# A change to a kernel

A Trainium2 kernel in Tile. Each change is traced through the code before it is run; then its result is given, and at the end why.

## The inputs

From the reference program:

~~~python
D_MODEL = 1024
BATCH = 1
SEQ = 2048
DEPTH = 1
GRID_W = 64
MIX_WIDTH = 2 * D_MODEL
HG_WIDTH = MIX_WIDTH // 2
HG_HEAD_DIM = 128
HG_HEADS = HG_WIDTH // HG_HEAD_DIM
HG_CHUNK = 32
NA_WIDTH = MIX_WIDTH - HG_WIDTH
NA_HEAD_DIM = 64
NA_HEADS = NA_WIDTH // NA_HEAD_DIM
NA_ROWS_MAX = 8
NA_KC = 16
NA_SPAN = 2 * NA_KC
IN_COLS = 5 * HG_WIDTH + 4 * NA_WIDTH
ADA_COLS = 3 * D_MODEL
DEEPNORM_ALPHA = (2 * DEPTH) ** 0.25
DEEPNORM_BETA = (8 * DEPTH) ** -0.25
LN_EPS = 1e-5
RMS_EPS = 1e-6
kernel_name = "hymba_hgrn2_natten_deepnorm_encoder"
_drawn_inputs = setup_inputs
def setup_inputs(seed: int = 0) -> dict:
    key = jax.random.key(seed)
    ks = jax.random.split(key, 12)
    f32 = jnp.float32
    x = jax.random.normal(ks[0], (BATCH, SEQ, D_MODEL), f32)
    c = jax.random.normal(ks[1], (BATCH, D_MODEL), f32)
    ada_w = jax.random.normal(ks[2], (DEPTH, D_MODEL, ADA_COLS), f32) * D_MODEL ** -0.5
    ada_b = jax.random.normal(ks[3], (DEPTH, ADA_COLS), f32) * 0.02
    w_in = jax.random.normal(ks[4], (DEPTH, D_MODEL, IN_COLS), f32) * D_MODEL ** -0.5
    lb_logits = jax.random.normal(ks[5], (2, DEPTH, HG_WIDTH), f32)
    hg_norm_g = 1.0 + 0.02 * jax.random.normal(ks[6], (DEPTH, HG_HEAD_DIM), f32)
    rpb = jax.random.normal(ks[7], (DEPTH, NA_HEADS, 2 * NA_ROWS_MAX - 1, 2 * NA_KC - 1), f32) * 0.1
    w_out = jax.random.normal(ks[8], (DEPTH, MIX_WIDTH, D_MODEL), f32) * (MIX_WIDTH ** -0.5 * DEEPNORM_BETA)
    ln_g = 1.0 + 0.02 * jax.random.normal(ks[9], (DEPTH, D_MODEL), f32)
    ln_b = 0.02 * jax.random.normal(ks[10], (DEPTH, D_MODEL), f32)
    return {"x": x, "c": c, "ada_w": ada_w, "ada_b": ada_b, "w_in": w_in, "lb_logits": lb_logits,
            "hg_norm_g": hg_norm_g, "rpb": rpb, "w_out": w_out, "ln_g": ln_g, "ln_b": ln_b}
def setup_inputs(seed=0):
    import zlib
    import numpy as np
    out = dict(_drawn_inputs(seed))
    spreads = {}
    factors = {'ada_b': 4.584, 'hg_norm_g': 68.912, 'rpb': 62.222, 'ln_g': 22.032, 'ln_b': 23.242}
    for name, (base, spread) in spreads.items():
        noise = np.random.default_rng([zlib.crc32(name.encode()), seed]).standard_normal(out[name].shape)
        drawn = base * np.exp(spread * noise) if base else spread * noise
        out[name] = __import__('jax').numpy.asarray(drawn.astype(out[name].dtype))
    for name, factor in factors.items():
        out[name] = (out[name] * factor).astype(out[name].dtype)
    return out
~~~

## The kernel

This version passes the check below. Parts that the changes do not touch are left out, as marked.

~~~python
import math
from contextlib import ExitStack, contextmanager
import concourse.bass as bass
import concourse.tile as tile
from concourse import mybir
from concourse.masks import make_identity
from concourse._compat import with_exitstack
F32 = mybir.dt.float32
F32R = mybir.dt.float32r
U32 = mybir.dt.uint32
AF = mybir.ActivationFunctionType
ALU = mybir.AluOpType
PSUM = bass.MemoryType.PSUM
D = 1024
SEQ = 2048
P = 128
KT = D // P
HALF = 1024
GRP = 512
NHEAD = 8
NPAIR = 8
GW = 64
BIG = -1.0e30
ECAP = 1.0e18
ALPHA = 2.0 ** 0.25
LN_EPS = 1e-5
PRI = 1500
RMS_EPS = 1e-6
KS = (0, 8, 24, 32)
@with_exitstack
def body(ctx: ExitStack, tc: tile.TileContext, t):
    nc = tc.nc
    dve, act, pool, pe = nc.vector, nc.scalar, nc.gpsimd, nc.tensor
    dma = nc.sync.dma_start
    x, out = t["x"], t["out"]
    cp = ctx.enter_context(tc.tile_pool(name="cp", bufs=1))
    pp = ctx.enter_context(tc.tile_pool(name="pp", bufs=2, space=PSUM))
# ... lines 38 to 49 stand in the diff
            return t[name]
# ... lines 51 to 57 stand in the diff
    sg_d = [dram(f"sgd{i}", (P, HALF)) for i in range(NHEAD)]
    nq_d = [dram(f"nq{i}", (P, 512)) for i in range(NPAIR)]
# ... lines 60 to 67 stand in the diff
        cnt[0] += 1
        f = sys._getframe(1)
        while f.f_code.co_name in ("ps", "short", "tl", "ot", "evac", "back"):
# ... lines 71 to 76 stand in the diff
    def ps(tag="mx"):
# ... lines 78 to 84 stand in the diff
    make_identity(nc, ident)
    ones = cp.tile([P, P], F32, name="ones")
    pool.memset(ones, 1.0)
    mska = cp.tile([P, P], F32, name="mska")
    dma(mska, t["mska"])
    mskd = cp.tile([P, 2, 32], F32, name="mskd")
    dma(mskd, t["mskd"])
    msks = cp.tile([P, 32], F32, name="msks")
    dma(msks, t["msks"])
    pdb = [cp.tile([P, 2 * P], F32, name=f"pdb{i}") for i in range(2)]
    for b in pdb:
        pool.memset(b, 0.0)
    pd_i = [0]
    eps_ln = cp.tile([P, 1], F32, name="eps_ln")
# ... lines 99 to 148 stand in the diff
        dve.tensor_scalar(v, var, scale, epst, op0=ALU.mult, op1=ALU.add)
        l = cp.tile([P, n], F32, tag="rs_l", name=nm("l"), bufs=4)
        act.activation(l, v, AF.Ln)
        act.activation(dst, l, AF.Exp, scale=-0.5)
        dve.tensor_mul(l, dst, dst)
        dve.tensor_mul(l, l, v)
        dve.tensor_scalar(l, l, -0.5, 1.5, op0=ALU.mult, op1=ALU.add)
        dve.tensor_mul(dst, dst, l)
    def ln_tile(src, dst):
        st = cp.tile([P, 2, 6], F32, tag="bnst", name=nm("bnst"), bufs=4)
        for i in range(2):
            dve.bn_stats(st[:, i, :], src[i])
        mv = cp.tile([P, 2], F32, tag="bnmv", name=nm("bnmv"), bufs=4)
        dve.bn_aggr(mv, st)
        r = cp.tile([P, 1], F32, tag="bnr", name=nm("bnr"), bufs=4)
        rstd_of(r, mv[:, 1:2], LN_EPS, 1.0)
        for i in range(2):
            dve.tensor_scalar(dst[i], src[i], mv[:, 0:1], r, op0=ALU.subtract, op1=ALU.mult)
    def xhat_tiles(g):
        xs = []
        for i in range(4):
            xt = [tl("x"), tl("x")]
            r0 = g * GRP + i * P
            for a in range(2):
                dma(xt[a], x[r0:r0 + P, a * 512:(a + 1) * 512])
            ln_tile(xt, xt)
# ... lines 175 to 181 stand in the diff
        act.activation(tmp, pt, AF.Identity, scale=scale1[:, k:k + 1], bias=shift[:, k:k + 1])
        dve.tensor_copy(hi, tmp)
        e_lo.tensor_tensor(lo, tmp, hi, op=ALU.subtract)
    hts = {}
    def h_alloc():
        for g in range(2):
# ... lines 188 to 219 stand in the diff
    l1m = cp.tile([P, 16], F32, name="l1m")
# ... lines 221 to 233 stand in the diff
    dma(normg, t["hg_norm_g"])
    sfb = [cp.tile([P, P], F32, name=f"sfb{u}") for u in range(NHEAD)]
    def sigmoid(e):
        dve.tensor_scalar_min(e, e, ECAP)
        act.activation(e, e, AF.Ln, bias=1.0)
        act.activation(e, e, AF.Exp, scale=-1.0)
    def rms_out(u, g, o_sb, sg, tok):
        sq = tl("t")
        act.activation(sq, o_sb, AF.Square)
        pss = ps("ss")
        pe.matmul(pss, ones, sq, start=True, stop=True)
        r = tl("t")
        act.activation(r, pss, AF.Ln, scale=1.0 / 128.0, bias=eps_rms)
        act.activation(r, r, AF.Exp, scale=-0.5)
        dve.tensor_mul(r, r, o_sb)
        yv = tl("t")
        pool.tensor_tensor(yv, r, sg, op=ALU.mult)
        dma(yT[u][:, tok:tok + 512], yv)
    def v4(tl, b):
        return tl.rearrange("p (n c) -> p n c", c=b)
    def hgrn_proj(u, half):
        st = {"e": {}, "q": [], "vt": [], "sg": []}
        for d, c0 in ((0, 2048), (1, 3072)):
            pz = proj((c0 + u * P) // P)
            with tc.high_priority(offset=PRI):
                for g in range(2):
                    e = tl("e")
                    act.activation(e, pz[g], AF.Exp, scale=-1.0)
                    st["e"][d, g] = e
        pq = proj(u)
        with tc.high_priority(offset=PRI):
            for g in range(2):
                q = tl("q")
                dve.tensor_copy(q, pq[g])
                st["q"].append(q)
        pi = proj((1024 + u * P) // P)
        with tc.high_priority(offset=PRI):
            for g in range(2):
                v = tl("vt")
                act.activation(v, pi[g], AF.Copy)
                st["vt"].append(v)
        pg = proj((4096 + u * P) // P)
        for g in range(2):
            with tc.high_priority(offset=PRI):
                gt = tl("gt")
                act.activation(gt, pg[g], AF.Copy, scale=normg[:, 0:1])
                r = tl("gt")
                act.activation(r, pg[g], AF.Exp, scale=-1.0)
            sigmoid(r)
            sg = tl("sg")
            pool.tensor_tensor(sg, gt, r, op=ALU.mult)
            st["sg"].append(sg)
        return st
    def hgrn(u, half, st):
        zs, qs, vts, sgs = st["e"], st["q"], st["vt"], st["sg"]
        S = {}
        if half == 1:
            S[0, 0] = sfb[u]
        ubs, decs, qibs, os_, vs = {}, {}, {}, {}, {}
        decb_all = tl("decb", shape=[P, 8])
        for g in range(2):
            q, vt = qs[g], vts[g]
            pv = ps("tr")
            for b in range(4):
                pe.transpose(pv[:, b * P:(b + 1) * P], vt[:, b * P:(b + 1) * P], ident)
            v = tl("v")
            act.activation(v, pv, AF.Copy)
            cs, ks = {}, {}
            for d in range(2):
                col = d * 8 + u
                e = zs[d, g]
                dve.tensor_scalar_min(e, e, ECAP)
                L = tl("g")
                act.activation(L, e, AF.Ln, bias=1.0)
# ... lines 308 to 313 left out
                for b in range(4):
                    lo, hi = b * P, (b + 1) * P
# ... lines 316 to 322 left out
            for d in range(2):
                c, k = cs[d], ks[d]
                last = 127 if d == 0 else 0
                ei = tl("ei")
                act.activation(ei, c, AF.Exp)
                dec = tl("dec", shape=[P, 4])
# ... lines 329 to 335 left out
                de = tl("de")
# ... lines 337 to 339 left out
                pk = ps("tr")
                for b in range(4):
                    pe.transpose(pk[:, b * P:(b + 1) * P], de[:, b * P:(b + 1) * P], ident)
                ke = tl("ke")
# ... lines 344 to 359 left out
                else:
                    if g == 0:
                        ub = tl("ub")
# ... lines 363 to 368 left out
            for d in range(2):
                c, k = cs[d], ks[d]
                mid = 7 if d == 0 else 8
                d0 = tl("d0")
# ... lines 373 to 378 left out
                for b in range(4):
                    for j in range(4):
                        o0 = b * P + j * 32
                        dst = pb[j * 32:(j + 1) * 32, d * P + b * 32:d * P + (b + 1) * 32]
                        pe.matmul(dst, d0[:, o0:o0 + 32], eq[:, o0:o0 + 32], start=True, stop=True, skip_group_check=True, tile_position=(0, j * 32))
            for w in (16, 32, 64):
# ... lines 385 to 397 left out
                act.activation(xq, xq, AF.Exp)
# ... lines 399 to 401 left out
                for b in range(4):
                    m = max(w, 32)
                    for j in range(P // m):
                        s0 = j * m
                        t0 = s0 if w == 16 else (j ^ 1) * m
                        pe.matmul(pa[s0:s0 + m, b * P + t0:b * P + t0 + m], xk[:, b * P + s0:b * P + s0 + m],
                                  xq[:, b * P + t0:b * P + t0 + m], start=True, stop=True, skip_group_check=True, tile_position=(0, s0))
            pm = tl("pm")
            dve.copy_predicated(v4(pm, P), mska.rearrange("p (o c) -> p o c", o=1).to_broadcast([P, 4, P]).bitcast(U32), v4(pa, P))
            pd = pdb[pd_i[0] % 2]
            pd_i[0] += 1
            for d in range(2):
                dve.copy_predicated(v4(pd[:, d * P:(d + 1) * P], 32), mskd[:, d:d + 1, :].to_broadcast([P, 4, 32]).bitcast(U32), v4(pb[:, d * P:(d + 1) * P], 32))
            ps_ = tl("pd", shape=[P, P])
            dve.tensor_tensor(ps_, pd[:, 0:P], pd[:, P:2 * P], op=ALU.add)
            for j in range(4):
                sl = slice(j * 32, (j + 1) * 32)
                dve.copy_predicated(v4(pm, P)[sl, :, sl], msks[sl].rearrange("p (o c) -> p o c", o=1).to_broadcast([32, 4, 32]).bitcast(U32), v4(ps_, 32)[sl])
            po = ps("po")
            for b in range(4):
# ... lines 422 to 425 left out
                pe.matmul(po[:, sl], v[:, sl], pm[:, sl], start=(b == 0), stop=not (has_f or has_b), skip_group_check=True)
                if has_f:
                    pe.matmul(po[:, sl], S[0, bb], qibs[0, g][:, sl], start=False, stop=not has_b, skip_group_check=True)
            os_[g] = po
        R = None
        if half == 0:
            ds_ = tl("dsuf", shape=[P, 8])
# ... lines 433 to 435 left out
        for g in (1, 0):
            po = os_[g]
            for b in range(3, -1, -1):
                sl = slice(b * P, (b + 1) * P)
                if R is not None:
                    pe.matmul(po[:, sl], R, qibs[1, g][:, sl], start=False, stop=True, skip_group_check=True)
                if half == 0 and g == 0 and b == 0:
                    break
                rn = tl("Sb", shape=[P, P])
                if R is None:
                    dve.tensor_copy(rn, ubs[g][:, sl])
                else:
                    dve.scalar_tensor_tensor(rn, R, decs[1, g][:, b:b + 1], ubs[g][:, sl], op0=ALU.mult, op1=ALU.add)
                R = rn
            ob = tl("t")
            act.activation(ob, po, AF.Copy)
            tk = slice(g * 512, (g + 1) * 512)
            if half == 0:
# ... lines 454 to 456 left out
                for b in range(4):
                    sl = slice(b * P, (b + 1) * P)
                    pool.tensor_scalar(qb[:, sl], qibs[1, g][:, sl], ds_[:, g * 4 + b:g * 4 + b + 1], 1.0, op0=ALU.mult, op1=ALU.mult)
                dma(qb_d[u][:, tk], qb)
            else:
                rms_out(u, g, ob, sgs[g], HALF + g * 512)
        if half == 1:
            for g in range(2):
                tk = slice(g * 512, (g + 1) * 512)
                qb, o1, sg = tl("cl"), tl("cl"), tl("cl")
                dma(qb, qb_d[u][:, tk])
                dma(o1, op_d[u][:, tk])
                dma(sg, sg_d[u][:, tk])
                po = ps("pc")
# ... lines 471 to 511 stand in the diff
        return bass.AP(tab.tensor, base.offset, [[64, nq], [nrow * 64, 16], [1, n * 64]])
    def load_bias(p, j, kind):
        bt = tl("bias", shape=[P, 15, 2, 32])
        bf = bt.rearrange("p a h k -> p (a h k)")
        jt = JT[j]
        if kind == "mid":
            dma(bf, table_ap(tint[p], 22, jt, 8, 0, 15))
        elif kind == "top":
            dma(bf[0:64, 0:11 * 64], table_ap(tint[p], 22, jt, 4, 4, 11))
            dma(bf[64:128, 0:8 * 64], table_ap(tedge[p], 15, jt, 4, 4, 8))
            pool.memset(bf[64:128, 8 * 64:11 * 64], BIG)
        else:
            pool.memset(bf[0:64, 0:4 * 64], BIG)
            dma(bf[0:64, 4 * 64:12 * 64], table_ap(tedge[p], 15, jt, 4, 0, 8))
            dma(bf[64:128, 0:12 * 64], table_ap(tint[p], 22, jt, 4, 4, 12))
        return bt
    pbuf, pb_i = [], [0]
    def natten_init(n):
        pbuf.clear()
        for i in range(n):
# ... lines 532 to 564 stand in the diff
            av = a.rearrange("p (j r c) -> p j r c", j=4, c=16)
            bv = b.rearrange("p (j r c) -> p j r c", j=4, c=16)
            dve.tensor_copy(av[0:64], rv[0:64])
            dve.tensor_copy(bv[64:128], rv[64:128])
# ... lines 569 to 582 stand in the diff
        def put_k(raw, n, off):
            o, i = slice(off, off + n), slice(0, n)
            dve.tensor_copy(KA[0:64, o], raw[0:64, i])
            dve.tensor_copy(KB[64:128, o], raw[64:128, i])
            act.activation(KA[64:128, o], KA[0:64, o], AF.Copy)
# ... lines 588 to 612 stand in the diff
                ws.append(w)
            for c in range(nr // 4):
                pv = ps("pt")
                for j in range(4):
# ... lines 617 to 638 stand in the diff
        (KA, KB, KL), QS, V, sgs = st["K"], st["Q"], st["V"], st["sg"]
        po = {}
        def tiles(R, j, bt):
            k0, nr = ((0, 11), (4, 15), (12, 15), (20, 12))[R]
            nk = nr * 32
            nch = (nk + P - 1) // P
            pts = []
            for hh in range(2):
                Q, K = (QS[R][hh], (KA, KB)[hh])
                qv = Q[:, j * P:(j + 1) * P]
                kr = (k0 - r_base)
                kv = K.rearrange("p (r c) -> p r c", c=GW)[:, kr:kr + nr, KS[j]:KS[j] + 32]
                lv = KL.rearrange("p (r c) -> p r c", c=GW)[:, kr:kr + nr, KS[j]:KS[j] + 32]
                hs_ = slice(hh * 64, hh * 64 + 64)
                sc = ps("sc")
                pe.matmul(sc[:, 0:nk], qv, kv, start=True, stop=False)
                pe.matmul(sc[:, 0:nk], qv[hs_], lv[hs_], start=False, stop=True)
                s = pbuf[pb_i[0] % len(pbuf)]
                pb_i[0] += 1
                mx = cp.tile([P, 3], F32, tag="mx", name=nm("mx"), bufs=6)
                dve.tensor_tensor_reduce(s[:, 0:nk].rearrange("p (r c) -> p r c", c=32), sc[:, 0:nk].rearrange("p (r c) -> p r c", c=32),
                                         bt[:, 0:nr, hh, :], scale=-0.125, scalar=3.0e38, op0=ALU.add, op1=ALU.min, accum_out=mx[:, 0:1])
                act.activation(s[:, 0:nk], s[:, 0:nk], AF.Exp, scale=-1.0, bias=mx[:, 0:1], accum_out=mx[:, 1:2])
                dve.reciprocal(mx[:, 2:3], mx[:, 1:2])
                pool.tensor_scalar(s[:, 0:nk], s[:, 0:nk], mx[:, 2:3], 1.0, op0=ALU.mult, op1=ALU.mult)
                ptp = ps("pt")
                for c in range(nch):
                    pe.transpose(ptp[:, c * P:(c + 1) * P], s[:, c * P:(c + 1) * P], ident)
                pt = tl("pt")
                if hh == 0:
                    dve.tensor_copy(pt[:, 0:nch * P], ptp[:, 0:nch * P])
                else:
                    act.activation(pt[:, 0:nch * P], ptp[:, 0:nch * P], AF.Copy)
                pts.append(pt)
            c0 = (k0 - r_base) // 4
            for c in range(nch):
                for hh in range(2):
                    hs_ = slice(hh * 64, hh * 64 + 64)
                    pe.matmul(po[R][hs_, j * P:(j + 1) * P], V[c0 + c][:, j * P + hh * 64:j * P + hh * 64 + 64], pts[hh][:, c * P:(c + 1) * P],
                              start=(c == 0), stop=(c == nch - 1), skip_group_check=True, tile_position=(0, hh * 64))
        def finish(R):
            yv = tl("yv")
            y4 = yv.rearrange("p (r j c) -> p j r c", j=4, c=16)
            o4 = po[R].rearrange("p (j r c) -> p j r c", j=4, c=16)[:, :, ::-1, :]
            s4 = sgs[R].rearrange("p (r j c) -> p j r c", j=4, c=16)
            for j in range(4):
                dve.tensor_tensor(y4[:, j], o4[:, j], s4[:, j], op=ALU.mult)
            dma(yT[8 + p][:, R * 512:(R + 1) * 512], yv)
        if half == 0:
            po[0] = ps("po")
# ... lines 689 to 691 left out
        else:
            po[1], po[2] = ps("po"), ps("po")
            for j in range(4):
                bt = load_bias(p, j, "mid")
                tiles(1, j, bt)
                tiles(2, j, bt)
            finish(1)
            finish(2)
            po[3] = ps("po")
# ... lines 701 to 731 stand in the diff
            for k in range(KT):
                a, b = short(F32R), short(F32R)
# ... lines 734 to 757 stand in the diff
        for ki, k in enumerate(KORD):
            for n in range(2):
                hi, lo = tl(f"wh{ki}_{n}", F32R), tl(f"wl{ki}_{n}", F32R)
                raw = ot("wraw", 3)
                dma(raw, t["w_out"][k * P:(k + 1) * P, n * 512:(n + 1) * 512])
                act.activation(hi, raw, AF.Copy)
                (pool if n else dve).tensor_tensor(lo, raw, hi, op=ALU.subtract)
                wo[k, n] = (hi, lo)
# ... lines 766 to 772 stand in the diff
        pzs, xts = {}, {}
# ... lines 774 to 780 stand in the diff
                q4 = KORD[qi_ * 4] // 4
                dma(yr.rearrange("p (a b) -> p a b", b=P), yq[q4][:, :, tk])
                yh, yl = ot("yh", 4, F32R), ot("yl", 4, F32R)
                act.activation(yh, yr, AF.Copy)
                pool.tensor_tensor(yl, yr, yh, op=ALU.subtract)
                for i in range(4):
                    kk = slice(i * P, (i + 1) * P)
                    f, l = (qi_ == 0 and i == 0), (qi_ == 3 and i == 3)
                    for n in range(2):
                        wh, wl = wo[q4 * 4 + i, n]
                        pe.matmul(pz[n], yh[:, kk], wh, start=f, stop=False)
                        pe.matmul(pz[n], yh[:, kk], wl, start=False, stop=False)
                        pe.matmul(pz[n], yl[:, kk], wh, start=False, stop=l)
        def out_fin(tt):
            tk = slice(tt * P, (tt + 1) * P)
            pz = pzs[tt]
# ... lines 797 to 799 left out
            for n in range(2):
                tmp = ot("tmp", 2)
                dve.tensor_tensor(tmp, pz[n], gt[n], op=ALU.mult)
                dve.scalar_tensor_tensor(xt[n], xt[n], ALPHA, tmp, op0=ALU.mult, op1=ALU.add)
            ln_tile(xt, xt)
            for n in range(2):
                pool.tensor_tensor(xt[n], xt[n], lng[n], op=ALU.mult)
                pool.tensor_tensor(xt[n], xt[n], lnb[n], op=ALU.add)
                dma(out[tk, n * 512:(n + 1) * 512], xt[n])
        for tt in range(3):
            out_part(tt, 0, 2)
        for tt in range(3):
            out_part(tt, 2, 4)
            out_fin(tt)
        for tt in range(3, 16):
            out_part(tt, 0, 4)
            out_fin(tt)
def _arrays(inp):
    import numpy as np
# ... lines 819 to 828 stand in the diff
    a["rpb"] = f["rpb"].reshape(2, 120, 31)
    a["w_out"] = f["w_out"].reshape(2 * D, D)
    a["ln_g"] = f["ln_g"].reshape(1, D)
    a["ln_b"] = f["ln_b"].reshape(1, D)
    s = np.arange(P)
    i, j = s[:, None], s[None, :]
    a["mska"] = (i // 16 != j // 16).astype(np.float32)
    i, j = s[:, None] % 32, np.arange(32)[None, :]
    same = i // 16 == j // 16
    a["mskd"] = np.stack([same & (i <= j), same & (i >= j)], 1).astype(np.float32)
    a["msks"] = same.astype(np.float32)
    return {k: np.ascontiguousarray(v) for k, v in a.items()}
def kernel(**inputs):
# ... lines 842 to 845 left out
    for name, a in _arrays(inputs).items():
        arrays[f"in_{name}"] = a
        t[name] = nc.dram_tensor(f"in_{name}", a.shape, mybir.dt.from_np(a.dtype), kind="ExternalInput").ap()
    t["out"] = nc.dram_tensor("out_0", (SEQ, D), F32, kind="ExternalOutput").ap()
# ... lines 850 to 852 left out
    return r.results[0]["out_0"].reshape(1, SEQ, D)
~~~

## The check

Each version is built for the chip and then run in the instruction-level simulator with its race detector on. The run must end, and the outputs must be finite and agree with the reference within bounds. A version can fail by a data race, a semaphore race, a deadlock, NaN or inf, wrong values, a read of memory that it has not written, or a refusal by the build. The simulator fills memory that was never written with NaN and refuses most reads of bytes that still belong to an earlier tile. Tile gives a tile its slot at its first write; tiles of one tag take their slots in the order in which the code first writes them, while other ready work may be reordered; a deadlock over slots is found when the kernel is built. The race detector takes semaphore waits and drains, with what follows from them, as order. Queue order serves between TensorE's matmuls and transposes, except in the row-tile case below; on another engine it does not order a compute instruction's write after an earlier compute instruction's read, whatever the distance. It also counts as data races, when nothing orders them, two engines on one PSUM bank and 32-partition quadrant, reads included; two matmuls from different row tiles of one tiling mode into one bank and quadrant; and two Pool instructions in which different Q7 cores both read or both write the same 16 partitions, the cores being counted from each operand's start partition. A wait on an engine's compute instruction covers its earlier compute instructions. Most reads of SBUF or PSUM bytes last written under another tensor's name are refused, padding included.

## Change 1, to the kernel above

~~~diff
--- before.py
+++ after.py
@@ -38,12 +38,17 @@
     main = ctx.enter_context(ExitStack())
     hp = main.enter_context(tc.tile_pool(name="hp", bufs=1))
     wp = main.enter_context(tc.tile_pool(name="wp", bufs=2))
+    sh = main.enter_context(tc.tile_pool(name="sh", bufs=2))
     cur = {}
     @contextmanager
-    def phase(name, bufs, psb={"mx": 6}, pmap={}):
-        with tc.tile_pool(name=name, bufs=1, reuse_waits="tile") as p, \
-                tc.tile_pool(name="p" + name, bufs=1, space=PSUM, reuse_waits="tile") as q:
-            cur.update(pool=p, bufs=bufs, psum=q, ps=psb, map=pmap, lo=pool if name[0] == "h" else dve)
+    def psum_phase(name, psb, pmap={}):
+        with tc.tile_pool(name="p" + name, bufs=1, space=PSUM, reuse_waits="tile") as q:
+            cur.update(psum=q, ps=psb, map=pmap)
+            yield
+    @contextmanager
+    def phase(name, bufs, smap={}):
+        with tc.tile_pool(name=name, bufs=1, reuse_waits="tile") as p:
+            cur.update(pool=p, bufs=bufs, smap=smap, lo=pool if name[0] == "h" else dve)
             yield
     def dram(name, shape, dt=F32):
         if name in t:
@@ -51,7 +56,7 @@
         return nc.dram_tensor(name, shape, dt, kind="Internal").ap()
     yq = [dram(f"yq{i}", (P, 4, SEQ)) for i in range(4)]
     yT = [yq[i // 4][:, i % 4, :] for i in range(16)]
-    gate_d = dram("gate_d", (P, D))
+    gate_d = dram("gate_d", (8, P))
     hs = [dram(f"hs{k}", (P, 2, HALF)) for k in range(KT)]
     op_d = [dram(f"op{i}", (P, HALF)) for i in range(NHEAD)]
     qb_d = [dram(f"qb{i}", (P, HALF)) for i in range(NHEAD)]
@@ -60,8 +65,8 @@
     nk_d = [dram(f"nk{i}", (P, 768)) for i in range(NPAIR)]
     nv_d = [dram(f"nv{i}", (P, 768)) for i in range(NPAIR)]
     ng_d = [dram(f"ng{i}", (P, 512)) for i in range(NPAIR)]
-    tedge = [dram(f"tedge{i}", (3, 16, 15, 2, 32)) for i in range(NPAIR)]
-    tint = [dram(f"tint{i}", (3, 16, 22, 2, 32)) for i in range(NPAIR)]
+    tedge = dram("tedge", (NPAIR, 3, 16, 15, 2, 32))
+    tint = dram("tint", (NPAIR, 3, 16, 22, 2, 32))
     cnt = [0]
     def nm(s):
         import sys
@@ -71,6 +76,9 @@
             f = f.f_back
         return f"{s}_{f.f_code.co_name}{f.f_lineno}_{cnt[0]}"
     def tl(tag, dt=F32, shape=None):
+        if tag in cur["smap"]:
+            tag = cur["smap"][tag]
+            return sh.tile([P, 512], dt, tag=tag, name=nm(tag), bufs=SH[tag])
         return cur["pool"].tile([P, 512] if shape is None else shape, dt, tag=tag, name=nm(tag), bufs=cur["bufs"].get(tag, 1))
     def short(dt=F32):
         return tl("s", dt)
@@ -78,7 +86,6 @@
         if tag == "pj":
             return pp.tile([P, 512], F32, tag=tag, name=nm("pj"))
         tag = cur["map"].get(tag, tag)
-        tag = tag if tag in cur["ps"] else "mx"
         return cur["psum"].tile([P, 512], F32, tag=tag, name=nm("ps"), bufs=cur["ps"][tag])
     act.preload_act_table_set("natural_log_exp_and_others")
     ident = cp.tile([P, P], F32, name="ident")
@@ -99,50 +106,29 @@
     pool.memset(eps_ln, LN_EPS)
     eps_rms = cp.tile([P, 1], F32, name="eps_rms")
     pool.memset(eps_rms, RMS_EPS)
-    c_sb = cp.tile([P, KT], F32, name="c_sb")
-    dma(c_sb, t["c"])
     adab = cp.tile([P, 24], F32, name="adab")
     dma(adab, t["ada_b"])
-    cact = cp.tile([P, KT], F32, name="cact")
-    ctmp = cp.tile([P, KT], F32, name="ctmp")
-    act.activation(ctmp, c_sb, AF.Exp, scale=-1.0)
-    dve.tensor_scalar_min(ctmp, ctmp, ECAP)
-    act.activation(ctmp, ctmp, AF.Ln, bias=1.0)
-    act.activation(ctmp, ctmp, AF.Exp, scale=-1.0)
-    dve.tensor_mul(cact, c_sb, ctmp)
     shift = cp.tile([P, KT], F32, name="shift")
     scale1 = cp.tile([P, KT], F32, name="scale1")
-    def ada_tile(j):
-        ws = []
-        for i in range(2):
-            w = tl("ada")
-            dma(w, t["ada_w"][j][:, i * 512:(i + 1) * 512])
-            ws.append(w)
-        return lambda k: ws[k // 4][:, (k % 4) * P:(k % 4 + 1) * P]
-    def modcol(m):
-        pm = ps()
-        for i, j in ((0, m), (1, 8 + m)):
-            w = ada_tile(j)
-            for k in range(KT):
-                pe.matmul(pm[:, i:i + 1], w(k), cact[:, k:k + 1], start=(k == 0), stop=(k == KT - 1))
-        dve.tensor_tensor(shift[:, m:m + 1], pm[:, 0:1], adab[:, m:m + 1], op=ALU.add)
-        dve.scalar_tensor_tensor(scale1[:, m:m + 1], pm[:, 1:2], 1.0, adab[:, 8 + m:9 + m], op0=ALU.add, op1=ALU.add)
+    gatec = cp.tile([P, KT], F32, name="gatec")
+    mod = {}
+    def mod_init():
+        c = mod["c"] = tl("cb", shape=[P, D])
+        dma(c, t["c"].to_broadcast([P, D]))
+        r = tl("ada", shape=[P, D])
+        act.activation(r, c, AF.Exp, scale=-1.0)
+        sigmoid(r)
+        dve.tensor_mul(c, c, r)
+    def modcol(j, dst, plus):
+        w = tl("ada", shape=[P, D])
+        dma(w, t["ada_w"][j])
+        s = cp.tile([P, 1], F32, tag="mods", name=nm("mods"), bufs=4)
+        dve.tensor_tensor_reduce(w, w, mod["c"], scale=1.0, scalar=0.0, op0=ALU.mult, op1=ALU.add, accum_out=s)
+        dve.scalar_tensor_tensor(dst, s, plus, adab[:, j:j + 1], op0=ALU.add, op1=ALU.add)
     def modgate():
-        gts = [short(), short()]
-        cbs = [short(), short()]
-        for i in range(2):
-            dma(gts[i], t["ada_bg"][:, i * 512:(i + 1) * 512].to_broadcast([P, 512]))
-        for k in range(KT):
-            dve.tensor_scalar_mul(cbs[k // 4][:, (k % 4) * P:(k % 4 + 1) * P], ones, cact[:, k:k + 1])
         for m in range(8):
-            w = ada_tile(16 + m)
-            pm = ps()
-            for k in range(KT):
-                pe.matmul(pm[:, 0:P], cbs[k // 4][:, (k % 4) * P:(k % 4 + 1) * P], w(k), start=(k == 0), stop=(k == KT - 1))
-            gs = gts[m // 4][:, (m % 4) * P:(m % 4 + 1) * P]
-            dve.tensor_tensor(gs, pm[:, 0:P], gs, op=ALU.add)
-        for i in range(2):
-            dma(gate_d[:, i * 512:(i + 1) * 512], gts[i])
+            modcol(16 + m, gatec[:, m:m + 1], 0.0)
+        dma(gate_d.rearrange("m p -> p m"), gatec)
     def rstd_of(dst, var, epst, scale, newton=True):
         n = dst.shape[1]
         v = cp.tile([P, n], F32, tag="rs_v", name=nm("v"), bufs=4)
@@ -175,7 +161,7 @@
             xs.append(xt)
         return xs
     def h_piece(xs, k, hi, lo, e_lo):
-        pt = ps()
+        pt = ps("pt")
         for i in range(4):
             pe.transpose(pt[:, i * P:(i + 1) * P], xs[i][k // 4][:, (k % 4) * P:(k % 4 + 1) * P], ident)
         tmp = short()
@@ -188,32 +174,35 @@
             for k in range(KT):
                 for s in range(2):
                     hts[g, k, s] = hp.tile([P, GRP], F32R, tag=f"h{g}_{k}_{s}", name=nm("h"))
-    def load_split(src, nb, dst_hi=None, dst_lo=None, e_lo=None):
+    def load_split(src, nb, alloc=None, pri=PRI):
         his, los = [], []
-        with tc.high_priority(offset=PRI):
+        with tc.high_priority(offset=pri):
             for i in range(nb):
                 raw = wp.tile([P, 512], F32, tag="wraw", name=nm("wr"))
                 dma(raw, src(i))
-                hi = wp.tile([P, 512], F32R, tag="whi", name=nm("wh"), bufs=3)
-                lo = wp.tile([P, 512], F32R, tag="wlo", name=nm("wl"), bufs=3)
+                if alloc:
+                    hi, lo = alloc("wh"), alloc("wl")
+                else:
+                    hi = wp.tile([P, 512], F32R, tag="whi", name=nm("wh"), bufs=3)
+                    lo = wp.tile([P, 512], F32R, tag="wlo", name=nm("wl"), bufs=3)
                 act.activation(hi, raw, AF.Copy)
                 cur["lo"].tensor_tensor(lo, raw, hi, op=ALU.subtract)
                 his.append(hi)
                 los.append(lo)
         return his, los
+    def proj_mm(pz, his, los, g, k):
+        wh = his[k // 4][:, (k % 4) * P:(k % 4 + 1) * P]
+        wl = los[k // 4][:, (k % 4) * P:(k % 4 + 1) * P]
+        for n, (a, b) in enumerate(((wh, hts[g, k, 0]), (wh, hts[g, k, 1]), (wl, hts[g, k, 0]))):
+            pe.matmul(pz, a, b, start=(k == 0 and n == 0), stop=(k == KT - 1 and n == 2))
     def proj(ct):
         wv = t["w_in"][ct]
         his, los = load_split(lambda i: wv[:, i * 512:(i + 1) * 512], 2)
         outs = []
         for g in range(2):
             pz = ps("pj")
-            n = 0
             for k in range(KT):
-                wh = his[k // 4][:, (k % 4) * P:(k % 4 + 1) * P]
-                wl = los[k // 4][:, (k % 4) * P:(k % 4 + 1) * P]
-                for a, b in ((wh, hts[g, k, 0]), (wh, hts[g, k, 1]), (wl, hts[g, k, 0])):
-                    pe.matmul(pz, a, b, start=(n == 0), stop=(n == 3 * KT - 1))
-                    n += 1
+                proj_mm(pz, his, los, g, k)
             outs.append(pz)
         return outs
     lbt = cp.tile([P, 16], F32, name="lbt")
@@ -221,13 +210,11 @@
     def lower_bounds():
         lg = cp.tile([P, 16], F32, name="lbl")
         dma(lg, t["lb_logits"])
-        pr = cp.tile([P, 16], F32, name="lbp")
-        dve.tensor_tensor(pr, lg, lg, op=ALU.subtract)
-        act.activation(pr, pr, AF.Exp)
-        rc = cp.tile([P, 16], F32, name="lbr")
-        dve.reciprocal(rc, pr)
-        dve.tensor_mul(pr, pr, rc)
-        dve.tensor_tensor(lbt, pr, pr, op=ALU.subtract)
+        dve.tensor_tensor(lbt, lg, lg, op=ALU.subtract)
+        act.activation(lbt, lbt, AF.Exp)
+        dve.reciprocal(lg, lbt)
+        dve.tensor_mul(lbt, lbt, lg)
+        dve.tensor_tensor(lbt, lbt, lbt, op=ALU.subtract)
         dve.tensor_scalar(l1m, lbt, -1.0, 1.0, op0=ALU.mult, op1=ALU.add)
         act.activation(l1m, l1m, AF.Ln)
     normg = cp.tile([P, 1], F32, name="normg")
@@ -471,41 +458,35 @@
                 pe.matmul(po, R, qb, start=True, stop=True)
                 dve.tensor_tensor(o1, po, o1, op=ALU.add)
                 rms_out(u, g, o1, sg, g * 512)
-    def bias_tables():
-        bigt = short()[:, 0:352]
+    def bias_fill():
+        bigt = tl("s")[:, 0:448]
         pool.memset(bigt, BIG)
-        for p in range(NPAIR):
-            flat = tint[p].rearrange("a q r h k -> (a q) (r h k)").rearrange("a (x y) -> (a x) y", y=352)
-            dma(flat[0:128, :], bigt)
-            dma(flat[128:192, :], bigt[0:64, :])
-        for hg in range(2):
-            rp = cp.tile([120, 31], F32, tag="rp", name=nm("rp"), bufs=2)
-            dma(rp, t["rpb"][hg])
-            nbs = []
-            for j in range(3):
-                nbt = short()
-                pool.memset(nbt, BIG)
-                nbs.append(nbt[0:120])
-            def put(j, i0, i1, kc0, dk, s0, ds):
-                n = i1 - i0
-                nbt = nbs[j]
-                o = i0 * 32 + kc0
-                dst = bass.AP(nbt.tensor, nbt[:, o:o + 1].offset, [list(nbt.ap[0]), [32 + dk, n], [1, 16]])
-                src = bass.AP(rp.tensor, rp[:, s0:s0 + 1].offset, [list(rp.ap[0]), [ds, n], [1, 16]])
-                dve.tensor_scalar(dst, src, 8.0, None, op0=ALU.mult)
-            put(0, 0, 9, 0, 0, 15, -1)
-            put(0, 9, 16, 1, 1, 7, 0)
-            put(1, 0, 16, 0, 1, 7, 0)
-            put(2, 0, 8, 8, 1, 7, 0)
-            put(2, 8, 16, 16, 0, 7, -1)
-            for h8 in range(8):
-                h = hg * 8 + h8
-                p, hh = h // 2, h % 2
-                for j in range(3):
-                    src = nbs[j][h8 * 15:(h8 + 1) * 15].rearrange("p (q k) -> p q k", k=32)
-                    dma(tedge[p][j].rearrange("q r h k -> r q h k")[:, :, hh, :], src)
-                    src = nbs[j][h8 * 15 + 3:h8 * 15 + 11].rearrange("p (q k) -> p q k", k=32)
-                    dma(tint[p][j].rearrange("q r h k -> r q h k")[7:15, :, hh, :], src)
+        rows = tint.rearrange("a j q r h k -> (a j q) (r h k)").rearrange("(x y) m -> y x m", y=P)
+        src = bigt.rearrange("p (o m) -> p o m", o=1).to_broadcast([P, 3, 448])
+        dma(rows[:, :, 0:448], src)
+        dma(rows[:, :, 960:1408], src)
+    def bias_tables(hg):
+        rp = cp.tile([120, 31], F32, tag="rp", name=nm("rp"))
+        dma(rp, t["rpb"][hg])
+        nbt = tl("nb", shape=[P, 1536])
+        pool.memset(nbt, BIG)
+        def put(j, i0, i1, kc0, dk, s0, ds):
+            n = i1 - i0
+            o = j * 512 + i0 * 32 + kc0
+            dst = bass.AP(nbt.tensor, nbt[:, o:o + 1].offset, [[nbt.ap[0][0], 120], [32 + dk, n], [1, 16]])
+            src = bass.AP(rp.tensor, rp[:, s0:s0 + 1].offset, [list(rp.ap[0]), [ds, n], [1, 16]])
+            dve.tensor_scalar(dst, src, 8.0, None, op0=ALU.mult)
+        put(0, 0, 9, 0, 0, 15, -1)
+        put(0, 9, 16, 1, 1, 7, 0)
+        put(1, 0, 16, 0, 1, 7, 0)
+        put(2, 0, 8, 8, 1, 7, 0)
+        put(2, 8, 16, 16, 0, 7, -1)
+        for h8 in range(8):
+            p, hh = (hg * 8 + h8) // 2, h8 % 2
+            src = nbt[h8 * 15 + 3:h8 * 15 + 11].rearrange("p (q k) -> p q k", k=32)
+            dma(tint[p].rearrange("j q r h k -> r (j q) h k")[7:15, :, hh, :], src)
+            src = nbt[h8 * 15:(h8 + 1) * 15].rearrange("p (q k) -> p q k", k=32)
+            dma(tedge[p].rearrange("j q r h k -> r (j q) h k")[:, :, hh, :], src)
     JT = (0, 1, 1, 2)
     def table_ap(tab, nrow, jt, nq, row0, n):
         base = tab[jt, 0, row0, 0, 0:1]
@@ -532,33 +513,26 @@
             b = tl("pbuf")
             pool.memset(b[:, 352:512], 0.0)
             pbuf.append(b)
-    def natten_proj(p, half):
-        r_base = 4 if half else 0
+    NCOL = (("q", 5120), ("k", 6144), ("v", 7168), ("g", 8192))
+    def evac(pt):
+        raw = tl("raw")
+        with tc.high_priority(offset=PRI):
+            act.activation(raw, pt, AF.Copy)
+        return raw
+    def natten_mm(p):
+        return {n: [evac(z) for z in proj((c + p * P) // P)] for n, c in NCOL}
+    def natten_post(p, half, raws):
         st = {"Q": {}, "V": {}, "sg": {}}
-        def evac(pt):
-            raw = tl("raw")
-            with tc.high_priority(offset=PRI):
-                act.activation(raw, pt, AF.Copy)
-            return raw
         def back(src, n0, n1):
-            raw = tl("raw")
+            raw = tl("bk")
             dma(raw[:, 0:n1 - n0], src[:, n0:n1])
             return raw
-        def gate_of(raw):
-            r = tl("raw")
-            act.activation(r, raw, AF.Exp, scale=-1.0)
-            sigmoid(r)
+        def gate_of(raw, R):
             sg = tl("sg")
-            pool.tensor_tensor(sg, raw, r, op=ALU.mult)
-            return sg
-        pg = proj((8192 + p * P) // P)
-        if half == 0:
-            st["sg"][0] = gate_of(evac(pg[0]))
-            dma(ng_d[p], evac(pg[1]))
-        else:
-            st["sg"][1] = gate_of(back(ng_d[p], 0, 512))
-            st["sg"][2] = gate_of(evac(pg[0]))
-            st["sg"][3] = gate_of(evac(pg[1]))
+            act.activation(sg, raw, AF.Exp, scale=-1.0)
+            sigmoid(sg)
+            pool.tensor_tensor(sg, raw, sg, op=ALU.mult)
+            st["sg"][R] = sg
         def put_q(raw, R):
             a, b = tl("Q", F32R), tl("Q", F32R)
             rv = raw.rearrange("p (r j c) -> p j r c", j=4, c=16)[:, :, ::-1, :]
@@ -569,14 +543,14 @@
             dve.tensor_tensor(av[64:128], rv[0:64], av[0:64], op=ALU.subtract)
             dve.tensor_tensor(bv[0:64], rv[64:128], bv[64:128], op=ALU.subtract)
             st["Q"][R] = (a, b)
-        pq = proj((5120 + p * P) // P)
+        r0, r1 = raws["q"]
         if half == 0:
-            put_q(evac(pq[0]), 0)
-            dma(nq_d[p], evac(pq[1]))
+            put_q(r0, 0)
+            dma(nq_d[p], r1)
         else:
             put_q(back(nq_d[p], 0, 512), 1)
-            put_q(evac(pq[0]), 2)
-            put_q(evac(pq[1]), 3)
+            put_q(r0, 2)
+            put_q(r1, 3)
         nt = (28 if half else 12) * GW
         KA, KB, KL = (tl(n, F32R, [P, nt]) for n in ("KA", "KB", "KL"))
         st["K"] = (KA, KB, KL)
@@ -588,25 +562,23 @@
             act.activation(KB[0:64, o], KB[64:128, o], AF.Copy)
             pool.tensor_tensor(KL[0:64, o], raw[0:64, i], KA[0:64, o], op=ALU.subtract)
             pool.tensor_tensor(KL[64:128, o], raw[64:128, i], KB[64:128, o], op=ALU.subtract)
-        pk = proj((6144 + p * P) // P)
+        r0, r1 = raws["k"]
         if half == 0:
-            r0 = evac(pk[0])
             put_k(r0, 512, 0)
             dma(nk_d[p][:, 0:256], r0[:, 256:512])
-            r1 = evac(pk[1])
             put_k(r1, 256, 512)
             dma(nk_d[p][:, 256:768], r1)
         else:
             put_k(back(nk_d[p], 0, 512), 512, 0)
             put_k(back(nk_d[p], 512, 768), 256, 512)
-            put_k(evac(pk[0]), 512, 768)
-            put_k(evac(pk[1]), 512, 1280)
+            put_k(r0, 512, 768)
+            put_k(r1, 512, 1280)
         def put_v(raw, n, chunk):
             nr = n // GW
             rv = raw[:, 0:n].rearrange("p (r c) -> p r c", c=GW)
             ws = []
             for ks_, st_ in ((0, 32), (8, 16)):
-                w = tl("vw")
+                w = tl("vw1" if ks_ else "vw0")
                 wv = w.rearrange("p (w r c) -> p w r c", w=2, c=32)[:, :, 0:nr, :]
                 src = bass.AP(rv.tensor, rv[:, 0, ks_:ks_ + 1].offset, [list(rv.ap[0]), [st_, 2], [GW, nr], [1, 32]])
                 (dve if ks_ else pool).tensor_scalar(wv, src, 1.0, 1.0, op0=ALU.mult, op1=ALU.mult)
@@ -617,22 +589,28 @@
                     w, i = ((ws[0], 0), (ws[1], 0), (ws[1], 1), (ws[0], 1))[j]
                     o = i * 256 + c * P
                     pe.transpose(pv[:, j * P:(j + 1) * P], w[:, o:o + P], ident)
-                vt = tl("V")
+                vt = tl("V2" if chunk + c > 4 else "V")
                 act.activation(vt, pv, AF.Copy)
                 st["V"][chunk + c] = vt
-        pv_ = proj((7168 + p * P) // P)
+        r0, r1 = raws["v"]
         if half == 0:
-            r0 = evac(pv_[0])
             put_v(r0, 512, 0)
             dma(nv_d[p][:, 0:256], r0[:, 256:512])
-            r1 = evac(pv_[1])
             put_v(r1, 256, 2)
             dma(nv_d[p][:, 256:768], r1)
         else:
             put_v(back(nv_d[p], 0, 512), 512, 0)
             put_v(back(nv_d[p], 512, 768), 256, 2)
-            put_v(evac(pv_[0]), 512, 3)
-            put_v(evac(pv_[1]), 512, 5)
+            put_v(r0, 512, 3)
+            put_v(r1, 512, 5)
+        r0, r1 = raws["g"]
+        if half == 0:
+            gate_of(r0, 0)
+            dma(ng_d[p], r1)
+        else:
+            gate_of(back(ng_d[p], 0, 512), 1)
+            gate_of(r0, 2)
+            gate_of(r1, 3)
         return st
     def natten(p, half, st):
         r_base = 4 if half else 0
@@ -701,31 +679,45 @@
             for j in range(4):
                 tiles(3, j, load_bias(p, j, "bot"))
             finish(3)
-    def run_units(pj, mix, half, hook=None):
-        st = pj(0, half)
-        for u in range(8):
-            nxt = None
-            mix(u, half, st)
-            if hook:
-                hook(u)
-            if u < 7:
-                nxt = pj(u + 1, half)
-            st = nxt
+    SH = {"e": 8, "q": 4, "vt": 2, "gt": 2, "sg": 4}
     HPS = ({"tr": 1, "pu": 1, "pa": 1, "pb": 1, "po": 2}, {"ss": "po", "pc": "po"})
-    NB = {"raw": 6, "sg": 6, "Q": 6, "V": 10, "vw": 3, "bias": 3, "pbuf": 6, "pt": 4, "yv": 1}
-    HB = {"e": 8, "q": 4, "vt": 2, "gt": 2, "sg": 4, "c": 4, "qi0": 1, "qi1": 3, "v": 2, "pm": 1, "ub": 1, "Sf": 6, "Sb": 5, "pd": 1, "dec": 4, "decb": 1, "dsuf": 1, "g": 4, "ei": 1, "de": 2, "ke": 1, "d0": 4, "x": 4, "t": 3, "cl": 3}
-    with phase("st", {"ada": 16, "x": 16, "s": 6}):
-        for m in range(8):
-            modcol(m)
-        h_alloc()
-        for g in range(2):
-            xs = xhat_tiles(g)
+    NPS = {"sc": 2, "pt": 2, "po": 2}
+    HB = {"c": 4, "qi0": 1, "qi1": 3, "v": 2, "pm": 1, "ub": 1, "Sf": 6, "Sb": 5, "pd": 1, "dec": 4, "decb": 1, "dsuf": 1, "g": 4, "ei": 1, "de": 2, "ke": 1, "d0": 4, "x": 4, "t": 3, "cl": 3}
+    SB_ = {"cb": 1, "ada": 5, "x": 16, "w3": 4, "nb": 2}
+    NB0 = {"V": 5, "pbuf": 5, "pt": 4, "yv": 1, "bias": 3, "x": 8, "s": 4}
+    NB1 = {"V": 6, "pbuf": 6, "pt": 4, "yv": 1, "bias": 3, "Q": 6}
+    SMS = {"raw": "e", "s": "sg", "w1": "q", "w2": "vt", "w2l": "gt"}
+    SM0 = {"raw": "e", "Q": "q", "sg": "sg", "vw0": "vt", "vw1": "gt", "e": "e", "q": "q", "vt": "vt", "gt": "gt"}
+    SMH = {"e": "e", "q": "q", "vt": "vt", "gt": "gt", "sg": "sg", "raw": "e"}
+    SM1 = {"raw": "e", "sg": "sg", "vw0": "vt", "vw1": "vt", "bk": "gt", "V2": "q"}
+    def startup():
+        mod_init()
+        xs = {0: xhat_tiles(0)}
+        ws = []
+        for i, (n, c) in enumerate(NCOL):
+            if i == 2:
+                xs[1] = xhat_tiles(1)
+            wv = t["w_in"][c // P]
+            ws.append(load_split(lambda a: wv[:, a * 512:(a + 1) * 512], 2, (lambda a: tl("w2l" if i == 2 and a == "wl" else f"w{i}", F32R)) if i else None, 0))
+        acc = {(0, 0): ps("pj"), (1, 0): ps("pj"), (2, 0): ps("sc"), (3, 0): ps("sc"), (0, 1): ps("po"), (1, 1): ps("po")}
+        for k in range(KT):
+            modcol(k, shift[:, k:k + 1], 0.0)
+            modcol(8 + k, scale1[:, k:k + 1], 1.0)
+            for g in range(2):
+                h_piece(xs[g], k, hts[g, k, 0], hts[g, k, 1], pool)
+            for (i, g), pz in acc.items():
+                proj_mm(pz, *ws[i], g, k)
+        raws = {n: [None, None] for n, _ in NCOL}
+        for i, g in ((0, 0), (1, 0), (0, 1), (1, 1), (2, 0), (3, 0)):
+            raws[NCOL[i][0]][g] = evac(acc[i, g])
+        for i in (2, 3):
+            pz = ps("pj")
             for k in range(KT):
-                h_piece(xs, k, hts[g, k, 0], hts[g, k, 1], pool if k % 2 else dve)
-        lower_bounds()
+                proj_mm(pz, *ws[i], 1, k)
+            raws[NCOL[i][0]][1] = evac(pz)
+        modgate()
+        return raws
     def n0_hook(u):
-        if u == 1:
-            modgate()
         if u in (2, 4):
             g = (u - 2) // 2
             xs = xhat_tiles(2 + g)
@@ -734,24 +726,42 @@
                 h_piece(xs, k, a, b, pool)
                 dma(hs[k][:, 0, g * GRP:(g + 1) * GRP], a.bitcast(F32))
                 dma(hs[k][:, 1, g * GRP:(g + 1) * GRP], b.bitcast(F32))
-    with phase("n0", {**NB, "x": 8, "ada": 4, "Q": 4, "V": 5, "s": 5, "pbuf": 5, "sg": 3, "raw": 6, "vw": 3}):
-        bias_tables()
-        natten_init(5)
-        run_units(natten_proj, natten, 0, n0_hook)
-    with phase("h0", HB, *HPS):
-        run_units(hgrn_proj, hgrn, 0)
+    def mixers(pj, mix, half, st, nxt, hook=None):
+        for u in range(8):
+            mix(u, half, st)
+            if hook:
+                hook(u)
+            st = pj(u + 1, half) if u < 7 else nxt()
+        return st
+    def natten_proj(p, half):
+        return natten_post(p, half, natten_mm(p))
+    h_alloc()
+    with psum_phase("n0", NPS):
+        with phase("st", SB_, SMS):
+            raws = startup()
+            bias_fill()
+            bias_tables(0)
+            bias_tables(1)
+            lower_bounds()
+        with phase("n0", NB0, SM0):
+            natten_init(5)
+            st = mixers(natten_proj, natten, 0, natten_post(0, 0, raws), lambda: hgrn_proj(0, 0), n0_hook)
+    def half1():
         h_alloc()
         for g in range(2):
             for k in range(KT):
                 for s in range(2):
                     dma(hts[g, k, s].bitcast(F32), hs[k][:, s, g * GRP:(g + 1) * GRP])
-        run_units(hgrn_proj, hgrn, 1)
-    with phase("n1", NB, {"sc": 2, "pt": 2, "po": 2}):
+        return hgrn_proj(0, 1)
+    with psum_phase("h", *HPS), phase("h", HB, SMH):
+        st = mixers(hgrn_proj, hgrn, 0, st, half1)
+        raws = mixers(hgrn_proj, hgrn, 1, st, lambda: natten_mm(0))
+    with psum_phase("n1", NPS), phase("n1", NB1, SM1):
         natten_init(6)
-        run_units(natten_proj, natten, 1)
+        mixers(natten_proj, natten, 1, natten_post(0, 1, raws), lambda: None)
     main.close()
     KORD = [0, 1, 2, 3, 4, 5, 6, 7, 8, 9, 10, 11, 12, 13, 14, 15]
-    with phase("wo", {}) as _, tc.tile_pool(name="op", bufs=1, reuse_waits="tile") as op:
+    with psum_phase("wo", {"mx": 6}), phase("wo", {}), tc.tile_pool(name="op", bufs=1, reuse_waits="tile") as op:
         wo = {}
         def ot(tag, bufs, dt=F32):
             return op.tile([P, 512], dt, tag=tag, name=nm(tag), bufs=bufs)
@@ -766,7 +776,7 @@
         lng, lnb, gt = [], [], []
         for i in range(2):
             cs_ = slice(i * 512, (i + 1) * 512)
-            for lst, src in ((lng, t["ln_g"][:, cs_].to_broadcast([P, 512])), (lnb, t["ln_b"][:, cs_].to_broadcast([P, 512])), (gt, gate_d[:, cs_])):
+            for lst, src in ((lng, t["ln_g"][:, cs_].to_broadcast([P, 512])), (lnb, t["ln_b"][:, cs_].to_broadcast([P, 512])), (gt, gate_d.rearrange("m p -> (m p)").rearrange("(o n) -> o n", o=1)[:, cs_].to_broadcast([P, 512]))):
                 a = ot("lnc", 6)
                 dma(a, src)
                 lst.append(a)
@@ -774,7 +784,7 @@
         def out_part(tt, q0, q1):
             tk = slice(tt * P, (tt + 1) * P)
             if q0 == 0:
-                pzs[tt] = [ps(), ps()]
+                pzs[tt] = [ps("mx"), ps("mx")]
             pz = pzs[tt]
             for qi_ in range(q0, q1):
                 yr = ot("yr", 3)
@@ -819,10 +829,9 @@
     f = {k: np.asarray(v) for k, v in inp.items()}
     a = {}
     a["x"] = f["x"].reshape(SEQ, D)
-    a["c"] = f["c"].reshape(KT, P).T
-    a["ada_w"] = f["ada_w"].reshape(KT, P, 24, P).transpose(2, 1, 0, 3).reshape(24, P, D)
+    a["c"] = f["c"].reshape(1, D)
+    a["ada_w"] = f["ada_w"].reshape(D, 24, P).transpose(1, 2, 0)
     a["ada_b"] = f["ada_b"].reshape(24, P).T
-    a["ada_bg"] = f["ada_b"].reshape(1, 3 * D)[:, 2 * D:]
     a["w_in"] = f["w_in"].reshape(KT, P, 72, P).transpose(2, 1, 0, 3).reshape(72, P, D)
     a["lb_logits"] = f["lb_logits"].reshape(16, P).T
     a["hg_norm_g"] = f["hg_norm_g"].reshape(P, 1)
~~~

### Trace

1. The hunks, in diff order.
   - Pools: `phase` is split into `psum_phase` (PSUM) and `phase` (SBUF). A pool `sh` is added, serving tags through `smap` and `SH`.
   - DRAM: `gate_d` becomes (8, P). `tedge` and `tint` each become one tensor.
   - `tl` gains the map and `ps` loses its fallback to "mx".
   - Modulation moves from matmuls to `tensor_tensor_reduce`, with a new `gatec`.
   - `load_split` gains `alloc` and `pri`; `proj_mm` is factored out.
   - `lower_bounds` works in place.
   - `bias_fill` and `bias_tables(hg)` are new forms.
   - `natten_proj` is split into `natten_mm` and `natten_post`, with tags `bk`, `vw0`, `vw1`, `V2`.
   - Drivers: `startup`, `mixers`, `half1`, and the size tables. The output phase reads the new gate layout.
   - Host: `c`, `ada_w` are re-laid; `ada_bg` goes.

2. Modulation values. `transpose(1, 2, 0)` makes `ada_w[j]` a [128 columns, 1024] block, and `c` is broadcast to [P, 1024]. `mod_init` forms exp(-c), `sigmoid(r)`, then c·r, which is the SiLU. `modcol` multiplies and adds along the free dimension, so `s[p]` is the dot product for column j·128+p. `adab[:, j:j + 1]` holds the same column's bias. Calls use j = k (shift, plus 0), 8+k (scale, plus 1) and 16+m (gate). All operands are SBUF fp32 starting at partition 0, so VectorE can take them. `cb` stays in "st" until `modgate()`, the last call of `startup`, so it is live for all 24 columns. `w` is overwritten in place at its own addresses. fp32 is not a 16-bit mode, and a two-tensor op has no two-port mode by the Trainium skill's VectorE page, so the half-split overlap hazard does not arise.

3. Gate through DRAM. `gate_d.rearrange("m p -> p m")` stores `gatec[p, m]` at m·128+p. The later read flattens "(m p)" and takes `cs_`, so column n·512+i gets its own gate on all partitions. The store has 4-byte runs: 1024 elements, far below the 65,535 descriptors per engine that the DMA page allows. It is slow, but each element is named once.

4. Lower bounds. `lbt` goes lg-lg = 0, exp gives 1, `reciprocal(lg, lbt)` gives 1, the product 1, the difference 0. The old code gave the same. `lower_bounds()` runs in "st", before `hgrn_proj(0, 0)` and every `hgrn`.

5. Bias tables. `tint` flattens to 8·3·16 = 384 rows of 22·64 = 1408 elements; with y=128, x is 3. The fill covers 0:448 (rows 0–6) and 960:1408 (rows 15–21). `bias_tables` writes `[7:15]`, which is 448:960. Does every element have a writer? For h8 from 0 to 7 and hg 0, 1, p runs 0–7 and hh 0, 1, so yes. The source column j·512+q·32+k matches "(j q) k" in the destination, and partitions h8·15+3 to +10 are 8 rows. `put` reaches 120 partitions at `o = j * 512 + ...`. `table_ap` takes its offset from `tint[p]`, which carries the pair's base, and its strides of 64 and nrow·64 hold inside a pair.

6. Startup PSUM. `acc` takes two "pj", two "sc", two "po"; `h_piece` uses two "pt". That is 8 banks of 2 KiB, one group per bank for the six `acc` banks, so no start flag clears another open group's bits. For k=0, n=0 start is set; for k=7, n=2 stop is set. Then "pj" is reused for (2, 1) and (3, 1) after the evacuations in the code above it.

7. Startup weights. i=0 uses `whi`/`wlo`, 2 of 3 slots. i=1: `w1` → "q", four tiles in 4 slots. i=2: `wh` → "vt" (2), `wl` → "gt" (2). i=3: `w3`, four of 4. Does the lambda capture a later i? It is called inside `load_split` in the same trip, so i is current. All four weights live together without exceeding slots. `x` holds 16 tiles in 16 slots. The eight `evac` tiles fill "e" exactly, and nothing else takes "e" until `natten_post` reads them. `h_piece` scratch and `bigt` rotate in "sg".

8. n0 tags. Pair u: `Q` takes 2 of 4 "q", each `put_v` takes one "vt" and one "gt", the gate takes one "sg". `natten_mm(u+1)` writes 8 "e" tiles, whose former readers all stand in `natten_post(u)`, earlier in the code. Could the last trip block? `hgrn_proj(0, 0)` follows `natten(7)` and needs 4 "e", 2 "q", 2 "vt", four rotating "gt" and 2 "sg". Each waits only on code before it. The hook needs `x` 8 and three "s" of 4, both in `NB0`.

9. h and n1 tags. `half1` reloads `hts` after the last half-0 projection, as written in `mixers`. `natten_mm(0)` runs while the half-1 `hts` are in place. In n1, chunks 0–4 use "V" (6 slots) and 5, 6 use `V2` → "q" (2 of 4). `vw0` and `vw1` share the two "vt" slots, and both are released by the transposes before the next `put_v`. `bk` has at most two live, since each is consumed right after its load. "Q" needs 6 of 6; "sg" 3 of 4. Waits point back to `natten(u)`, never forward.

10. Stale bytes in shared slots. With n=256, `put_v` writes columns i·256 to i·256+127 of w, and `o = i * 256 + c * P` with c=0 reads only those. `back` writes 0:n and its users read 0:n. `put_q` fills both halves of a and b. `sg` is fully written by Exp first. `V` and `V2` copy 512 columns of a fully written bank. No padding read appears.

11. Space, worst phase n1. hp 32·2048 = 65,536; wp 8·2048 = 16,384; sh 20·2048 = 40,960. n1 has V6, pbuf6, pt4, yv1, Q6 = 23·2048 = 47,104, bias 3·3840 = 11,520, K 3·7168 = 21,504. Sum 203,008. cp: large tiles 1536+256+128+2048+4096 = 8064. Small ones at 32-byte padding: eps, adab, shift, scale1, gatec 256; rs_v and rs_l 256; bnst 256; bnmv, bnr, mods 384; lbt, l1m, lbl 192; normg 32; rp 128; mx 192; together 1696. Total 212,768 against 224−16 KiB, about 208 KiB, by the SBUF page's figure. It fits, but narrowly. "st" needs 4+20+32+8+12 = 76 KiB = 77,824, less than n1's 80,128.

12. PSUM tags without the fallback. `natten` and `put_v` use sc, pt, po; `hgrn` shows tr, pa, pb, po, with ss and pc mapped; the output phase asks for "mx". All exist in their tables. "pu" is present for the hidden lines.

13. Weighing. No printed line gives wrong indices, an unwritten read or a slot cycle. The riskiest new access is the shared `sh` slots that outlive a phase; `raws` in "e" is closed by `natten_post` reading all eight before `natten_mm(1)` writes. The remaining exposure is the narrow margin of space and the strided gate store. The forecast is a pass.

Verdict before the run: it passes the check (chance of passing: 81 in 100).

### Result

The version passed the check.

## Why change 1 passed

A near version deadlocked:

~~~text
DeadlockException: Deadlock detected!
Tile x_xhat_tiles156_89_305 (needed by I-307, InstDMACopy from kernel.py::159) is waiting for a slot of tag 'x' of pool 'st' (bufs=12); all of that tag's slots are held by x_xhat_tiles156_35_155, x_xhat_tiles156_36_156, x_xhat_tiles156_42_176, x_xhat_tiles156_43_177, x_xhat_tiles156_49_197, x_xhat_tiles156_50_198, x_xhat_tiles156_56_218, x_xhat_tiles156_57_219, x_xhat_tiles156_75_263, x_xhat_tiles156_76_264, x_xhat_tiles156_82_284, x_xhat_tiles156_83_285.
[cut]
~~~

From that version to this one:

~~~diff
--- before.py
+++ after.py
@@ -684,8 +684,8 @@
     NPS = {"sc": 2, "pt": 2, "po": 2}
     HB = {"c": 4, "qi0": 1, "qi1": 3, "v": 2, "pm": 1, "ub": 1, "Sf": 6, "Sb": 5, "pd": 1, "dec": 4, "decb": 1, "dsuf": 1, "g": 4, "ei": 1, "de": 2, "ke": 1, "d0": 4, "x": 4, "t": 3, "cl": 3}
-    SB_ = {"cb": 1, "ada": 4, "x": 12, "wh": 6, "wl": 6}
-    NB0 = {"V": 5, "pbuf": 5, "pt": 4, "yv": 1, "bias": 3, "x": 6, "s": 4, "nb": 1}
+    SB_ = {"cb": 1, "ada": 5, "x": 16, "w3": 4, "nb": 2}
+    NB0 = {"V": 5, "pbuf": 5, "pt": 4, "yv": 1, "bias": 3, "x": 8, "s": 4}
     NB1 = {"V": 6, "pbuf": 6, "pt": 4, "yv": 1, "bias": 3, "Q": 6}
-    SMS = {"raw": "e", "s": "sg"}
+    SMS = {"raw": "e", "s": "sg", "w1": "q", "w2": "vt", "w2l": "gt"}
     SM0 = {"raw": "e", "Q": "q", "sg": "sg", "vw0": "vt", "vw1": "gt", "e": "e", "q": "q", "vt": "vt", "gt": "gt"}
     SMH = {"e": "e", "q": "q", "vt": "vt", "gt": "gt", "sg": "sg", "raw": "e"}
@@ -699,5 +699,5 @@
                 xs[1] = xhat_tiles(1)
             wv = t["w_in"][c // P]
-            ws.append(load_split(lambda i: wv[:, i * 512:(i + 1) * 512], 2, (lambda a: tl(a, F32R)) if i else None, 0))
+            ws.append(load_split(lambda a: wv[:, a * 512:(a + 1) * 512], 2, (lambda a: tl("w2l" if i == 2 and a == "wl" else f"w{i}", F32R)) if i else None, 0))
         acc = {(0, 0): ps("pj"), (1, 0): ps("pj"), (2, 0): ps("sc"), (3, 0): ps("sc"), (0, 1): ps("po"), (1, 1): ps("po")}
         for k in range(KT):
@@ -719,6 +719,4 @@
         return raws
     def n0_hook(u):
-        if u == 0:
-            bias_tables(1)
         if u in (2, 4):
             g = (u - 2) // 2
@@ -742,8 +740,9 @@
         with phase("st", SB_, SMS):
             raws = startup()
+            bias_fill()
+            bias_tables(0)
+            bias_tables(1)
             lower_bounds()
         with phase("n0", NB0, SM0):
-            bias_fill()
-            bias_tables(0)
             natten_init(5)
             st = mixers(natten_proj, natten, 0, natten_post(0, 0, raws), lambda: hgrn_proj(0, 0), n0_hook)
~~~

`startup` creates `xs[0]`, eight "x" tiles, and then `xs[1]`, eight more, before the first `h_piece` appears in the code. `h_piece` transposes `xs[i][k // 4]`, so no tile of `xs[0]` is finished with before k = 3, and half of them not before k = 7.

In the same loop, g = 1 at k = 0 already transposes from all four rows of `xs[1]`. Its `ps("pt")` and scratch tiles are first written in code order, ahead of the later k of g = 0. All sixteen tiles must therefore be held together, and `"x": 16` in `SB_` gives each its own slot.

The near version had `"x": 12`. Its message lists twelve holders, eight from the first `xhat_tiles` call and four from the second. The waiting tile, `x_xhat_tiles156_89_305`, is the thirteenth: the first tile of the third row block of `xs[1]`. Nothing could free a slot for it.

The deciding rule comes from the code and the message: tiles live at once under one tag must not outnumber its slots. The space for the extra slots comes partly from moving weights to idle shared tags. By the printed shapes, "st" needs 77,824 bytes against 80,128 for "n1".

The trace in hindsight. The forecast was right. Step 7 decided it: "`x` holds 16 tiles in 16 slots" matches two calls of eight and the near version's stop at twelve. It gives the count without showing why fewer would block.

Step 11 recounts to 80,128 for "n1", 203,008 without cp and 212,768 in all, narrowly under about 208 KiB. Its phrase "worst phase n1" has no sum for "h", whose `Sf` shape stands in left-out lines, so that ranking was partly a guess. The pass settles that the build found space and no slot cycle, and that the shared "e" slots carry `raws` across the phases. Nothing here was run on a chip.

To carry over. When a setup phase is reordered to load two groups before either is consumed, count every tile of a tag created before its first release, and check that releases do not depend on tiles still waiting for slots.
